# A change to a kernel

A Trainium2 kernel in Tile. Each change is traced through the code before it is run; then its result is given, and at the end why.

## The inputs

From the reference program:

~~~python
D_MODEL = 1024
BATCH = 1
SEQ = 256
DEPTH = 1
HEAD_DIM = 64
MIX_WIDTH = D_MODEL
FOX_WIDTH = MIX_WIDTH // 2
SB_WIDTH = MIX_WIDTH - FOX_WIDTH
N_FOX_HEADS = FOX_WIDTH // HEAD_DIM
N_SB_HEADS = SB_WIDTH // HEAD_DIM
IN_PROJ_WIDTH = 3 * FOX_WIDTH + 3 * SB_WIDTH + N_FOX_HEADS
Q_BLOCK = 128
N_MEM = 256
N_XATTN_HEADS = 4
XATTN_HEAD_DIM = D_MODEL // N_XATTN_HEADS
N_GROUPS = 4
EXPERTS_PER_GROUP = 4
N_EXPERTS = N_GROUPS * EXPERTS_PER_GROUP
TOP_K_IN_GROUP = 2
D_FF_EXPERT = D_MODEL // 4
EPS = 1e-6
DEPTH_2 = 2
GRID_W = 64
CTX_LEN = 256
GROUP_W = D_MODEL // N_GROUPS
A_HEADS = GROUP_W // HEAD_DIM
A_KV_HEADS = A_HEADS // 2
A_WINDOW = 128
BLK = 128
CONV_CH = GROUP_W
CONV_K = 31
C_HEADS = GROUP_W // HEAD_DIM
C_QK_DIM = HEAD_DIM // 2
C_V_DIM = HEAD_DIM
D_HEADS = GROUP_W // HEAD_DIM
NA_KH = 8
NA_KW = 16
FFN_HIDDEN = -(-8 * D_MODEL // (3 * 256)) * 256
IN_WIDTH = sum(PROJ_SIZES)
SPLIT_IDX = tuple(int(v) for v in np.cumsum(PROJ_SIZES)[:-1])
def setup_inputs(seed=0):
    out = dict(first_inputs(seed))
    for name, value in second_inputs(seed + 1).items():
        if name != "x":
            out[name + "_2"] = value
    return out
def setup_inputs(seed=0):
    import zlib
    import numpy as np
    out = dict(_drawn_inputs(seed))
    spreads = {}
    factors = {'norm_fox_out': 2.826,
     'norm_sb_out': 2.811,
     'norm_xattn': 8.0,
     'norm_mem': 8.0,
     'norm_ffn': 3.066,
     'b_router_group': 195.369,
     'b_router_expert': 6.523,
     'attn_sink_2': 34.484,
     'conv_b_2': 8.0,
     'conv_ln_g_2': 10.114,
     'conv_ln_b_2': 50.886,
     'diff_lq1_2': 8.0,
     'diff_lk1_2': 8.0,
     'diff_lq2_2': 7.302,
     'diff_lk2_2': 8.0,
     'diff_subln_g_2': 11.863,
     'na_rpb_2': 44.591,
     'norm_final': 7.928,
     'norm2_g_2': 3.949}
    for name, (base, spread) in spreads.items():
        noise = np.random.default_rng([zlib.crc32(name.encode()), seed]).standard_normal(out[name].shape)
        drawn = base * np.exp(spread * noise) if base else spread * noise
        out[name] = __import__('jax').numpy.asarray(drawn.astype(out[name].dtype))
    for name, factor in factors.items():
        out[name] = (out[name] * factor).astype(out[name].dtype)
    return out
~~~

## The kernel

This version passes the check below. Parts that the changes do not touch are left out, as marked.

~~~python
import math
import numpy as np
import concourse.bass as bass
import concourse.tile as tile
from concourse import mybir
F32 = mybir.dt.float32
F32R = mybir.dt.float32r
BF = mybir.dt.bfloat16
I32 = mybir.dt.int32
AF = mybir.ActivationFunctionType
ALU = mybir.AluOpType
AX = mybir.AxisListType
PS = bass.MemoryType.PSUM
P = 128
D = 1024
T = 256
KC = 8
NEG = -1e30
EPS = 1e-6
FF = 2816
# ... lines 21 to 26 stand in the diff
    i = np.arange(P)
    c = {}
    c["ident"] = (i[:, None] == i[None, :]).astype(np.float32)
# ... lines 30 to 52 left out
    dmask = np.tile(dm, (2, 4))
    def rope(dim):
# ... lines 55 to 64 left out
    cc, sc = rope(32)
    four = np.broadcast_to(np.array([4, 3, 2, 1], np.float32), (P, 4))
    slots = np.broadcast_to(np.arange(1, 65, dtype=np.float32), (P, 64))
    fold = (i[:, None] % 64 == np.arange(64)[None, :]).astype(np.float32)
    masks = np.concatenate([c["cmask"], c["lmask"], c["smask"], dmask], axis=1)
    adasel = (i[:, None] % 32 == np.arange(2)[None, :]).astype(np.float32)
    return np.concatenate([base, four, slots, fold, adasel, ca, sa, cc, sc, masks], axis=1)
NBASE = P * len(_CONST) + 134
NCONST = NBASE + 4 * T
# ... lines 74 to 84 left out
def _layout(inp):
# ... lines 86 to 92 left out
    def put(name, a):
        nonlocal off
        a = np.ascontiguousarray(a).reshape(P, -1)
        _SMALL[name] = (off, a.shape[1])
        off += a.shape[1]
        cols.append(a)
# ... lines 99 to 110 left out
    for l in range(2):
# ... lines 112 to 120 left out
        put(f"subln_{l}", np.tile(g["diff_subln_g_2"][l], 2))
# ... lines 122 to 130 left out
    gu = np.concatenate([g["w_exp_gate"][0], g["w_exp_up"][0]], axis=2).reshape(16, 2, 4, P, 512)
# ... lines 132 to 139 left out
    for l in range(2):
        out[f"w_ada_{l}"] = _pack(g["w_ada_2"][l], 256)
        out[f"w_in2_{l}"] = _pack(g["w_in_2"][l][:, pin], 256)
        out[f"w_out2_{l}"] = _pack(g["w_out_2"][l][pout], 256)
        out[f"w_g_{l}"] = _pack(g["w_gate_2"][l], 256)
        out[f"w_u_{l}"] = _pack(g["w_up_2"][l], 256)
# ... lines 146 to 152 stand in the diff
    def __init__(self, nc, tc, ins, out, small):
        self.nc, self.tc, self.ins, self.out, self.small_at = nc, tc, ins, out, small
        self.n_ev = 0
    cur = ""
    def mark(self, label):
        if label[:1] != "+":
            self.cur = label
        if self.marks is not None:
            self.marks.append((self.nc.next_id(), label))
    def sm(self, name, i=None, n=1):
        o, w = self.small_at[name]
        if i is None:
            return self.small[:, o:o + w]
        return self.small[:, o + i:o + i + n]
    def cst(self, name):
        i = _CONST.index(name)
        return self.const[:, i * P:(i + 1) * P]
    @staticmethod
    def kt(t, n=T):
        return t.rearrange("p (k n) -> p k n", n=n)
    def mm(self, ps, a, b, start, stop):
        self.nc.tensor.matmul(ps, a, b, start=start, stop=stop, skip_group_check=True)
    def bank(self, pool, name):
        return pool.tile([P, 512], F32, name=name)
    def act_pair(self, pool, n=KC, tag="x", w=T):
        return tuple(pool.tile([P, n, w], F32R, name=tag + s) for s in "hl")
    def evict(self, out, ps):
        self.n_ev += 1
        if self.n_ev % 2:
            self.nc.scalar.copy(out, ps)
        else:
            self.nc.vector.tensor_copy(out, ps)
    def split(self, hi, lo, src):
        self.nc.scalar.copy(hi, src)
        self.nc.vector.tensor_sub(lo, src, hi.bitcast(F32))
    def wtile(self, src, kc, cw):
        nc = self.nc
        w = []
        n = kc // 2 * cw
        for i in range(2):
            r = self.wraw.tile([P, 1024], F32, name="wraw")[:, :n]
            nc.sync.dma_start(r, src[:, i * n:i * n + n])
            hi = self.whi.tile([P, 1024], F32R, name="whi")
            lo = self.wlo.tile([P, 1024], F32R, name="wlo")
            nc.scalar.copy(hi[:, :n], r)
            nc.vector.tensor_sub(lo[:, :n], r, hi[:, :n].bitcast(F32))
            hv, lv = self.kt(hi[:, :n], cw), self.kt(lo[:, :n], cw)
            w += [(hv[:, k], lv[:, k]) for k in range(kc // 2)]
        return w
# ... lines 202 to 212 left out
        ps = self.bank(*(pool or (self.ps_mm, "mm")))
# ... lines 214 to 216 left out
        ps = self.bank(self.ps_mm, "mm")
# ... lines 218 to 222 left out
    def rstd(self, ps, inv):
        nc = self.nc
        a = self.st.tile([P, T], F32, name="rs_a")
        y = self.st.tile([P, T], F32, name="rs_y")
        u = self.st.tile([P, T], F32, name="rs_u")
        nc.scalar.activation(u, ps, AF.Ln, scale=inv, bias=self.eps)
        nc.scalar.activation(y, u, AF.Exp, scale=-0.5)
        nc.vector.tensor_scalar(a, ps, -0.5 * inv, -0.5 * EPS, op0=ALU.mult, op1=ALU.add)
        nc.vector.tensor_mul(u, a, y)
        nc.vector.tensor_mul(u, u, y)
        nc.vector.scalar_tensor_tensor(y, u, 1.5, y, op0=ALU.add, op1=ALU.mult)
        return y
    def sumsq(self, x, kc, lhs):
        nc = self.nc
        ps = self.bank(self.ps_t, "pt")[:, :T]
        for h in range(0, kc, 2):
            n = min(2, kc - h)
            sq = self.kt(self.sq.tile([P, 2 * T], F32, name="sq")[:, :n * T])
            nc.scalar.activation(sq, x[:, h:h + n], AF.Square)
            parts = [sq[:, i] for i in range(n)]
            if h + 2 < kc:
                red = self.sq.tile([P, T], F32, name="red")
                nc.vector.tensor_add(red, parts[0], parts[1])
                parts = [red]
            for i, p in enumerate(parts):
                self.mm(ps, lhs, p, h == 0 and i == 0, h + 2 >= kc and i == n - 1)
        return ps
    def norm(self, x, kc, gain, act, keep=None):
# ... lines 251 to 260 left out
    def norm_mod(self, x, gs, sh, act):
        nc = self.nc
        r = self.rstd(self.sumsq(x, KC, self.ones), 1.0 / D)
        for k in range(KC):
            y = self.yt.tile([P, T], F32, name="ym")
            hi, lo = act[0][:, k], act[1][:, k]
            nc.vector.scalar_tensor_tensor(y, x[:, k], gs(k), r, op0=ALU.mult, op1=ALU.mult)
            nc.scalar.activation(hi, y, AF.Identity, bias=sh(k))
            nc.vector.scalar_tensor_tensor(lo, y, sh(k), hi.bitcast(F32), op0=ALU.add, op1=ALU.subtract)
    def norm_out(self, x, gain):
        nc = self.nc
        r = self.rstd(self.sumsq(x, KC, self.ones), 1.0 / D)
        for k in range(KC):
            nc.vector.scalar_tensor_tensor(x[:, k], x[:, k], gain(k), r, op0=ALU.mult, op1=ALU.mult)
    def soft(self, ss, nk, sink=None, scale=1.0):
        nc = self.nc
        n = len(ss)
        nm = self.tiny.tile([P, 16], F32, name="nm")
        mx, sm, r, t = (nm[:, 4 * i:4 * i + n] for i in range(4))
        ps = []
# ... lines 281 to 298 left out
        ps = self.bank(self.ps_t, "pt")
        for j, b in enumerate(blocks):
            self.nc.tensor.transpose(ps[:, j * P:(j + 1) * P], b, self.cst("ident"))
# ... lines 302 to 315 left out
    def pv(self, po, qt, v, pT):
# ... lines 317 to 319 left out
    def run(self, stop=None):
        nc, tc = self.nc, self.tc
        from contextlib import ExitStack
        with ExitStack() as st:
# ... lines 324 to 332 left out
            self.ctx = k.tile([P, KC, T], F32, name="ctx")
            self.small = k.tile([P, self.ins["small"].shape[1]], F32, name="small")
            self.const = k.tile([P, NBASE], F32, name="const")
# ... lines 336 to 345 left out
            nc.vector.tensor_copy(self.constb[:, 0:P], self.cst("ident"))
            self.identb, self.cmask, self.lmask, self.smask = (self.constb[:, i * P:(i + 1) * P] for i in range(4))
            self.dmask = self.constb[:, 4 * P:]
            o = len(_CONST) * P
            self.four = self.const[:, o:o + 4]
            self.slots = self.const[:, o + 4:o + 68]
            self.fold = self.const[:, o + 68:o + 132]
            self.adasel = self.const[:, o + 132:o + 134]
# ... lines 354 to 387 stand in the diff
        for name, n in (("mm", 2), ("s", 3), ("t", 2), ("o", 1)):
            setattr(self, "ps_" + name, st.enter_context(self.tc.tile_pool(name=f"ps_{name}_{tag}", bufs=n, space=PS, **PSW)))
    def finish(self):
# ... lines 391 to 407 stand in the diff
        with tc.tile_pool(name="m1", bufs=1) as m:
            xn = self.act_pair(m)
            wf = self.kt(self.sm("w_f"), 8)
            pf = self.bank(self.ps_s, "s")
            def gates(h, y):
                for tt in range(2):
                    for k in range(2):
# ... lines 415 to 421 stand in the diff
            nc.scalar.activation(f[:, 1], f[:, 0], AF.Abs)
            nc.scalar.activation(f[:, 2], f[:, 1], AF.Exp, scale=-1.0)
            nc.scalar.activation(f[:, 1], f[:, 2], AF.Ln, bias=1.0)
            nc.vector.scalar_tensor_tensor(f[:, 3], f[:, 0], 0.0, f[:, 1], op0=ALU.min, op1=ALU.subtract)
            pc = self.bank(self.ps_t, "pt")
            self.mm(pc[0:8, 0:P], f[:, 3, 0:8], self.cst("tri"), True, True)
            self.mm(pc[0:8, P:2 * P], f[:, 3, 0:8], self.ones, False, False)
            self.mm(pc[0:8, P:2 * P], f[:, 3, 8:16], self.cst("tri"), False, True)
            ncT = m.tile([8, T], F32, name="ncT")
            nc.scalar.mul(ncT, pc[0:8, 0:T], -1.0)
            masks = self.wraw.tile([P, 1024], F32, name="wraw")
            nc.sync.dma_start(masks[:, 0:NMASK], self.ins["const"][:, NCONST:])
            nc.vector.tensor_copy(self.constb[:, P:], masks[:, 0:NMASK])
            oc = m.tile([P, KC, T], F32, name="oc")
            for side in range(2):
                self.mark("m1")
# ... lines 438 to 464 stand in the diff
        self.mark("fox")
        for c in range(2):
            po = self.bank(self.ps_o, "po")
            h = 4 * half + 2 * c
            for qt in range(2):
                nk = P * (qt + 1)
                ss = [self.bank(self.ps_s, "s")[:, :nk] for i in range(2)]
                for i, s in enumerate(ss):
                    bs = slice(64 * i, 64 * i + 64)
                    mm(s, q[bs, c, qt * P:qt * P + P], k[bs, c, :nk], True, False)
                for i, s in enumerate(ss):
                    mm(s, self.cst("ident")[0:8, h + i:h + i + 1].to_broadcast([8, P]), ncT[:, :nk], False, False)
                    mm(s[:, nk - P:nk], self.identb, self.cmask, False, True)
# ... lines 478 to 483 stand in the diff
        ntri = self.cst("ntri")
        self.mark("sb")
        for c in range(2):
            po = self.bank(self.ps_o, "po")
            pT = self.pt.tile([P, 2, 4, P], F32, name="pT").rearrange("p h n q -> p h (n q)")
            zs = [self.bank(self.ps_s, "s") for i in range(2)]
            for ks, qs, zc in ((0, 0, slice(0, T)), (P, P, slice(T, T + P))):
                for i, z in enumerate(zs):
                    bs = slice(64 * i, 64 * i + 64)
                    mm(z[:, zc], k[bs, c, ks:ks + P], q[bs, c, qs:T], ks == 0, False)
            for i, z in enumerate(zs):
# ... lines 495 to 500 left out
                nc.scalar.activation(a, a, AF.Ln, bias=1.0)
# ... lines 502 to 504 left out
                mm(z[:, T:384], ntri, sp[:, T:384], False, True)
                nc.scalar.activation(pT[:, i, 0:384], z[:, 0:384], AF.Exp)
            for j, w0, w1, o in ((0, 0, T, slice(0, T)), (1, T, 384, slice(P, T))):
# ... lines 508 to 518 stand in the diff
        self.mv = self.b1.tile([P, 2, D], F32, name="mv")
        for t in range(4):
            self.evict(self.mk[:, 2 * t:2 * t + 2], self.kt(self.fpair(self.wtile(self.ins["w_xkv"][t], KC, 256), mn)))
            yield
        for t in range(4):
            ps = self.tpair(self.wtile(self.ins["w_xkv"][4 + t], KC, 256), mn)
            self.evict(self.mv[:, :, t * T:(t + 1) * T], self.kt(ps))
            yield
    def xattn(self):
        nc, tc = self.nc, self.tc
        mm = self.mm
        self.mark("xa")
# ... lines 531 to 537 stand in the diff
            ox = self.act_pair(m)
            k, v = self.mk, self.mv
            self.mark("xatt")
            for h in range(4):
                pT = self.pt.tile([P, 2, 4, P], F32, name="pT").rearrange("p h n q -> p (h n q)")
                ss = [self.bank(self.ps_s, "s") for qt in range(2)]
                for qt, s in enumerate(ss):
                    for j in range(2):
                        mm(s[:, :T], q[:, 2 * h + j, qt * P:qt * P + P], k[:, 2 * h + j], j == 0, j == 1)
                ps, r = self.soft(ss, T, scale=0.0625)
                for qt, p in enumerate(ps):
                    nc.vector.tensor_scalar(p[:, :T], p[:, :T], r[:, qt:qt + 1], None, op0=ALU.mult)
                self.transp(pT[:, 0:512], [p[:, kc * P:kc * P + P] for kc in range(2) for p in ps])
                pT = self.kt(pT[:, 0:512])
                po = self.bank(self.ps_o, "po")
                for j in range(2):
# ... lines 554 to 563 stand in the diff
        nc = self.nc
        mm = self.mm
        self.mark("route")
        b1 = self.b1
        wr = self.kt(self.sm("w_router"), 20)
        ps = self.bank(self.ps_s, "s")
        self.xt = tuple(b1.tile([P, 2, D], F32R, name=nm) for nm in ("mk", "mv"))
        def use(h, y):
            for tt in range(2):
                for k in range(2):
                    mm(ps[:, tt * 20:tt * 20 + 20], y[:, k, tt * P:tt * P + P], wr[:, h + k],
                       tt == 0 and h + k == 0, h + k == KC - 1)
            pt = self.bank(self.ps_t, "pt")
            for tt in range(2):
                for k in range(2):
# ... lines 579 to 584 stand in the diff
        lg = r[:, :, 0:20]
        V.tensor_add(lg, self.kt(ps[:, 0:40], 20), self.sm("b_router").rearrange("p (o n) -> p o n", o=1).to_broadcast([P, 2, 20]))
        bc = lambda v, n=4: v.to_broadcast([P, 2, n])
# ... lines 588 to 590 left out
        def first_max(val, mx, oh, t1, t2):
            V.tensor_reduce(mx, val, axis=AX.X, op=ALU.max)
            V.tensor_tensor(t1, val, bc(mx), op=ALU.is_equal)
# ... lines 594 to 602 left out
        V.tensor_reduce(t2, t1, axis=AX.X, op=ALU.add)
# ... lines 604 to 614 left out
        V.tensor_scalar(t2, ex, 1.0, None, op0=ALU.add)
# ... lines 616 to 622 left out
        gate, sel = a(64, 16), a(80, 16)
        V.tensor_mul(cells(sel), grid(og, True), grid(o1, False))
        V.tensor_mul(cells(gate), grid(og, True), grid(t1, False))
        self.gate = b1.tile([P, 2, 16, 2], F32R, name="gate")
        V.tensor_copy(self.gate[:, :, :, 0], gate)
        V.tensor_sub(self.gate[:, :, :, 1], gate, self.gate[:, :, :, 0].bitcast(F32))
        ps = self.bank(self.ps_t, "pt")
# ... lines 630 to 641 left out
    def moe(self):
        nc, tc = self.nc, self.tc
        self.mark("moe")
        with tc.tile_pool(name="moe", bufs=1) as self.mp, tc.tile_pool(name="ps_y", bufs=1, space=PS, **PSW) as self.ps_y, \
                tc.tile_pool(name="ps_r", bufs=4, space=PS, **PSW) as self.ps_r:
            self.moe_round(0)
            most = nc.values_load(self.most[0:1, 0:1], min_val=0, max_val=T)
            with tc.If(most > 64):
                self.moe_round(1)
                with tc.If(most > 128):
                    self.moe_round(2)
                    with tc.If(most > 192):
                        self.moe_round(3)
        self.exp_tables()
    def moe_round(self, r):
        nc, mp = self.nc, self.mp
# ... lines 658 to 665 stand in the diff
            pos = mp.tile([P, 2, 16], F32, name="pos")
            V.tensor_scalar(pos, self.pos, -64.0 * r, None, op0=ALU.add)
        for tt in range(2):
            V.tensor_tensor(G[:, tt], pos[:, tt].rearrange("p (e o) -> p e o", o=1).to_broadcast([P, 16, 64]),
# ... lines 670 to 699 stand in the diff
            nc.gpsimd.tensor_copy(gd.rearrange("p t (h s) -> p t h s", h=2),
# ... lines 701 to 753 stand in the diff
            V.tensor_add(xs, xs, self.kt(yps[j]))
    def ada_prep(self):
        nc = self.nc
        c = self.sm("c")
        e = self.work.tile([P, 16], F32, name="cs_e")
        self.cs = self.keep.tile([P, KC, 32], F32, name="cs")
# ... lines 760 to 763 left out
    def ada_tiles(self):
        nc = self.nc
        mm = self.mm
        for l in range(2):
            for t in range(24):
                yield
                ps = self.bank(self.ps_mm, "mm")
                row = self.work.tile([P, T], F32, name="adarow", bufs=1)
                for h in range(2):
                    raw = self.kt(self.wraw.tile([P, 1024], F32, name="wraw"))
                    nc.sync.dma_start(raw, self.kt(self.ins[f"w_ada_{l}"][t])[:, 4 * h:4 * h + 4])
                    for g in range(4):
                        mm(ps[32 * g:32 * g + 32, 0:T], self.cs[:, 4 * h + g], raw[:, g], h == 0, h == 1)
                self.evict(row, ps[:, 0:T])
                pf = self.bank(self.ps_t, "pt")
# ... lines 779 to 781 left out
                b = self.sm(f"b_ada_{l}", c0, 2)
                a = self.ada[l][t // 4][:, c0 % 8:c0 % 8 + 2]
                up = lambda v: v.rearrange("p (c o) -> p c o", o=1).to_broadcast([P, 2, 2])
                nc.vector.tensor_add(a, pf[:, 0:4].rearrange("p (c s) -> p c s", s=2), up(b))
                if t // 4 in (1, 4):
                    g = self.sm(f"norm{1 if t // 4 == 1 else 2}_{l}", c0 % 8, 2)
                    nc.vector.scalar_tensor_tensor(a, a, 1.0, up(g), op0=ALU.add, op1=ALU.mult)
    def ad(self, l, which, s):
        return lambda c: self.ada[l][which][:, c, s:s + 1]
    def kv_tiles(self, pool, tag):
        kv = {}
        kv["ka"] = pool.tile([P, 1, T], F32, name=tag + "ka")
        kv["va"] = pool.tile([P, 2, P], F32, name=tag + "va")
        for g in "cd":
            kv["k" + g] = pool.tile([P, 2, T], F32, name=tag + "k" + g)
            kv["v" + g] = pool.tile([P, 2, T], F32, name=tag + "v" + g)
        return kv
    def ctx_chain(self):
# ... lines 800 to 815 stand in the diff
                o = res[:, 2 * t + c]
# ... lines 817 to 851 stand in the diff
        res = [(self.x, 0), (self.ctx, 1)][:2 - l]
        n = T * len(res)
        with tc.tile_pool(name=f"ffn{l}", bufs=1) as m:
            act = self.act_pair(m, w=n)
# ... lines 856 to 868 stand in the diff
                        else:
                            ps += [self.bank(pool, b) for c in range(2)]
                            self.fgemm(ps, w, act)
                    for i in range(len(pg)):
                        s = self.work.tile([P, 512], F32, name="silu")
                        nc.scalar.activation(s, pg[i], AF.Silu)
                        nc.vector.tensor_mul(s, s, pu[i])
                        k = 2 // len(pg)
                        sl = slice(cp + i * k, cp + i * k + k)
                        self.split(hh[:, sl], hl[:, sl], self.kt(s, n))
                for oc in range(8):
                    w = self.wtile(self.ins[f"w_d_{l}{hf}"][oc], nc_, P)
                    ps = self.bank(self.ps_mm, "mm")
                    self.fgemm([ps[:, :n]], w, (hh, hl))
# ... lines 883 to 904 stand in the diff
        act = streams[0][0]
        roped = streams[0][2]
        nk = T * len(kvs)
        def qproj(t, scale, which):
            q = m.tile([P, 2, T], F32, name=tag + "q", bufs=2)
            ps = self.fpair(W(t), act)
            if roped and which is not None:
                self.rope(q, ps, scale, which)
# ... lines 913 to 927 left out
        def scores(q, g, c, rows, qt, more=None):
            ss = [self.bank(self.ps_s, "s") for _ in rows]
            kc = 0 if g == "a" else c
            more = more or (lambda i: ())
# ... lines 932 to 945 left out
        acc = m.tile([P, 2, T], F32, name=tag + "acc")
        nc.vector.memset(ub[:, :, 0:15], 0.0)
        nc.vector.memset(ub[:, :, T + 15:T + 30], 0.0)
        e = self.work.tile([P, 512], F32, name="silu")
# ... lines 950 to 961 left out
        lam = m.tile([P, 8], F32, name=tag + "lam")
# ... lines 963 to 975 left out
        yield
        for c in range(2):
            po = self.bank(self.ps_o, "po")
            for qt in range(2):
                ps, r = self.soft(scores(q, "c", c, [slice(b, b + 32) for b in range(0, P, 32)], qt), nk)
                for i in range(0, 4, 2):
                    p0, p1 = ps[i][:, :nk], ps[i + 1][:, :nk]
# ... lines 983 to 993 stand in the diff
        w = W(1)
        for a, kv, rp, _ in streams:
            ps = self.fpair(w, a)
            vaf = self.work.tile([P, 512], F32, name="silu")[:, :T]
            self.evict(vaf, ps[:, T:2 * T])
            if rp:
                self.rope(kv["ka"], ps, 1.0, 0)
# ... lines 1001 to 1003 left out
        yield
        q = qproj(0, 0.125, 0)
        yield
        for c in range(2):
            po = self.bank(self.ps_o, "po")
            for qt in range(2):
                o = P * (1 - qt)
# ... lines 1011 to 1018 stand in the diff
        q = qproj(7, 0.125, None)
        yield
        vproj(9, "d")
        yield
        self.mark(tag + "LN")
        ps = self.bank(self.ps_t, "pt")
        for c in range(2):
            mm(ps[:, :T], self.ones, acc[:, c], c == 0, c == 1)
        mu = self.sq.tile([P, T], F32, name="red")
        nc.scalar.mul(mu, ps[:, :T], 1.0 / 256)
        for c in range(2):
            nc.vector.tensor_sub(acc[:, c], acc[:, c], mu)
        r = self.rstd(self.sumsq(acc, 2, self.ones), 1.0 / 256)
        for c in range(2):
            nc.vector.tensor_mul(acc[:, c], acc[:, c], r)
            nc.vector.tensor_scalar(acc[:, c], acc[:, c], self.sm(f"conv_ln_g_{l}", c), self.sm(f"conv_ln_b_{l}", c),
# ... lines 1035 to 1055 stand in the diff
        nc.scalar.activation(out, out, AF.Exp)
        nc.scalar.activation(out, out, AF.Ln, bias=1.0)
        nc.scalar.activation(out, out, AF.Exp, scale=-1.0)
def kernel(**inputs):
    import concourse.bacc as _bacc
    from concourse.bass_utils import run_bass_kernel_spmd as _run
    arrays = _layout(inputs)
    nc = _bacc.Bacc("TRN2", target_bir_lowering=False, num_devices=1, dynamic_dma_scratch_size=1024)
    ins = {k: nc.dram_tensor(f"in_{k}", v.shape, mybir.dt.from_np(v.dtype), kind="ExternalInput").ap() for k, v in arrays.items()}
# ... lines 1065 to 1071 left out
~~~

## The check

Each version is built for the chip and then run in the instruction-level simulator with its race detector on. The run must end, and the outputs must be finite and agree with the reference within bounds. A version can fail by a data race, a semaphore race, a deadlock, NaN or inf, wrong values, a read of memory that it has not written, or a refusal by the build. The simulator fills memory that was never written with NaN and refuses most reads of bytes that still belong to an earlier tile. Tile gives a tile its slot at its first write; tiles of one tag take their slots in the order in which the code first writes them, while other ready work may be reordered; a deadlock over slots is found when the kernel is built.

## Change 1, to the kernel above

~~~diff
--- before.py
+++ after.py
@@ -21,6 +21,9 @@
 NF = FF // P
 LATE = 1500
 PSW = dict(reuse_waits="tile")
+PLAN = {"n0": "aaaa", "q00": "a", "k00": "a", "v00": "ammmmm", "q01": "a", "k01": "a", "v01": "ammmmm", "q10": "a", "k10": "a", "v10": "acc",
+        "q11": "a", "k11": "a", "v11": "acc", "o": "aa", "x": "cc", "h3": "cccc", "r": "ccccc", "n1": "aa", "y0": "aaaa",
+        "y0.13": "aaaaaaaaaa", "F0": "aaaa", "F0.4": "aa", "F0.8": "aa", "y1": "aaaaaa"}
 FSPLIT = (((0, 8), (8, 8), (16, 6)), ((0, 12), (12, 10)))
 _CONST = ["ident", "ntri", "tri", "perm_a", "perm_c", "blk64"]
 def _constants():
@@ -146,7 +149,7 @@
         for i, (c0, n) in enumerate(FSPLIT[l]):
             out[f"w_d_{l}{i}"] = _pack(g["w_down_2"][l][c0 * P:(c0 + n) * P], P)
         b = g["na_rpb_2"][l][:, dr, dc]
-        out[f"rpb_{l}"] = np.ascontiguousarray(b.reshape(4, 2, P, T).transpose(2, 0, 1, 3)).reshape(P, 8 * T)
+        out[f"rpb_{l}"] = np.ascontiguousarray(b.reshape(2, 2, 2, P, T).transpose(3, 0, 2, 1, 4)).reshape(P, 8 * T)
     return out
 class Net:
     marks = None
@@ -354,34 +357,36 @@
             self.ada = [[k.tile([P, KC, 2], F32, name=f"ada{l}{i}") for i in range(6)] for l in range(2)]
             self.exp_tables()
             self.ada_prep()
-            self.gens = {"ada": self.ada_tiles()}
-            with tc.tile_pool(name="b1", bufs=1) as self.b1:
-                with ExitStack() as ps:
-                    self.cc = ps.enter_context(tc.tile_pool(name="cc", bufs=1))
-                    self.psum(ps, "a")
-                    self.gens["mem"] = self.mem_kv()
-                    self.gens["ctx"] = self.ctx_chain()
-                    self.mixer1()
-                    if stop == "mix":
+            self.gens = {"a": self.ada_tiles()}
+            with tc.tile_pool(name="cc", bufs=1) as self.cc:
+                with tc.tile_pool(name="b1", bufs=1) as self.b1:
+                    with ExitStack() as ps:
+                        self.psum(ps, "a")
+                        self.gens["m"] = self.mem_kv()
+                        self.gens["c"] = self.ctx_chain()
+                        self.mixer1()
+                        if stop == "mix":
+                            return self.finish()
+                        self.xattn()
+                        if stop == "xattn":
+                            return self.finish()
+                        self.route()
+                    self.moe()
+                    if stop == "moe":
                         return self.finish()
-                    self.xattn()
-                    if stop == "xattn":
-                        return self.finish()
-                    self.route()
-                    self.run_all("ctx")
-                self.moe()
-                if stop == "moe":
-                    return self.finish()
-            self.psum(st, "b")
-            self.rp = pool("rope", 1)
-            self.rope_t = self.rp.tile([P, 4, T], F32, name="rope_t")
-            nc.sync.dma_start(self.rope_t, self.kt(self.ins["const"][:, NBASE:NCONST]))
-            self.norm_out(self.x, lambda c: self.sm("norm_final", c))
-            self.fill("ada", 5)
-            for l in range(2):
-                self.layer(l, stop)
-                if stop and stop.startswith(f"l{l}"):
-                    return self.finish()
+                self.psum(st, "b")
+                self.norm_out(self.x, lambda c: self.sm("norm_final", c))
+                self.at("n1")
+                self.mix(0)
+            if stop == "l0mix":
+                return self.finish()
+            self.ffn(0)
+            if stop == "l0x":
+                return self.finish()
+            self.mix(1)
+            if stop == "l1mix":
+                return self.finish()
+            self.ffn(1)
             self.norm_out(self.x, lambda c: self.sm("final_g", c))
             self.finish()
     def psum(self, st, tag):
@@ -391,17 +396,14 @@
         self.nc.sync.dma_start(self.kt(self.out), self.x)
     def exp_tables(self):
         self.nc.scalar.preload_act_table_set("natural_log_exp_and_others")
-    def fill(self, name, n):
-        g = self.gens[name]
-        self.mark("+" + name)
-        for _ in range(n):
-            try:
-                next(g)
-            except StopIteration:
-                break
+    def at(self, site):
+        for g in PLAN.get(site, ""):
+            self.fill(g, 1)
+    def fill(self, g, n=10 ** 6):
+        self.mark({"a": "+ada", "m": "+mem", "c": "+ctx"}[g])
+        for _, _ in zip(range(n), self.gens[g]):
+            pass
         self.mark(self.cur)
-    def run_all(self, name):
-        self.fill(name, 10 ** 6)
     def mixer1(self):
         nc, tc = self.nc, self.tc
         self.mark("m1")
@@ -415,7 +417,7 @@
                         self.mm(pf[:, tt * 8:tt * 8 + 8], y[:, k, tt * P:tt * P + P], wf[:, h + k],
                                 tt == 0 and h + k == 0, h + k == KC - 1)
             self.norm(self.x, KC, lambda c: self.sm("norm_mix", c), xn, gates)
-            self.fill("ada", 4)
+            self.at("n0")
             f = m.tile([P, 4, 16], F32, name="f")
             for tt in range(2):
                 nc.vector.tensor_add(f[:, 0, tt * 8:tt * 8 + 8], pf[:, tt * 8:tt * 8 + 8], self.sm("b_forget"))
@@ -438,27 +440,28 @@
                 W = lambda i: self.wtile(self.ins["w_in"][side * 6 + i], KC, 256)
                 for half in range(2):
                     q, kk, v = (m.tile([P, 2, T], F32, name=nm, bufs=2) for nm in "qkv")
+                    sh = f"{side}{half}"
                     nc.scalar.mul(q, self.kt(self.fpair(W(half), xn)), 0.125)
-                    self.fill("ada", 1)
+                    self.at("q" + sh)
                     self.evict(kk, self.kt(self.fpair(W(2 + half), xn)))
-                    self.fill("ada", 1)
+                    self.at("k" + sh)
                     self.evict(v, self.kt(self.tpair(W(4 + half), xn)))
-                    self.fill("ada", 1)
-                    self.fill(*(("ctx", 3) if side else ("mem", 5)))
+                    self.at("v" + sh)
                     (self.fox if side == 0 else self.stick)(q, kk, v, oc[:, side * 4:side * 4 + 4], ncT, half)
-            self.fill("ctx", 2)
+            self.fill("m")
             self.mark("m1out")
             mx = self.act_pair(m)
             for side in range(2):
                 s = slice(side * 4, side * 4 + 4)
                 self.norm(oc[:, s], 4, lambda c: self.sm("norm_out", side * 4 + c), (mx[0][:, s], mx[1][:, s]))
-            self.fill("ada", 2)
+            self.at("o")
             self.proj_add("w_out", mx)
     def proj_add(self, name, act):
         for t in range(4):
             ps = self.fpair(self.wtile(self.ins[name][t], KC, 256), act)
             xs = self.x[:, 2 * t:2 * t + 2]
             self.nc.vector.tensor_add(xs, xs, self.kt(ps))
+            self.at(f"{name}{t}")
     def fox(self, q, k, v, oc, ncT, half):
         nc = self.nc
         mm = self.mm
@@ -478,6 +481,7 @@
                 pT = self.weigh(*self.soft(ss, nk), qt + 1)
                 self.pv(po, qt, [[v[:, j, c * P + b:c * P + b + 64] for b in (0, 64)] for j in range(qt + 1)], pT)
             self.evict(oc[:, 2 * half + c], po[:, 0:T])
+            self.at(f"f{half}{c}")
     def stick(self, q, k, v, oc, ncT, half):
         nc = self.nc
         mm = self.mm
@@ -508,11 +512,12 @@
                 for i in range(2):
                     mm(po[64 * i:64 * i + 64, o], v[:, j, c * P + 64 * i:c * P + 64 * i + 64], pT[:, i, w0:w1], j == 0, j == 1)
             self.evict(oc[:, 2 * half + c], po[:, 0:T])
+            self.at(f"s{half}{c}")
     def mem_kv(self):
         nc = self.nc
         mem = self.b1.tile([P, KC, T], F32, name="mk")
         nc.sync.dma_start(mem, self.kt(self.ins["mem"]))
-        mn = self.act_pair(self.b1, tag="f")
+        mn = self.act_pair(self.cc, tag="f")
         self.norm(mem, KC, lambda c: self.sm("norm_mem", c), mn)
         yield
         self.mk = self.b1.tile([P, KC, T], F32, name="mk")
@@ -531,7 +536,7 @@
         with tc.tile_pool(name="xa", bufs=1) as m:
             xn = self.act_pair(m)
             self.norm(self.x, KC, lambda c: self.sm("norm_xattn", c), xn)
-            self.fill("ctx", 2)
+            self.at("x")
             q = m.tile([P, KC, T], F32, name="q")
             for t in range(4):
                 self.evict(q[:, 2 * t:2 * t + 2], self.kt(self.fpair(self.wtile(self.ins["w_xq"][t], KC, 256), xn)))
@@ -554,10 +559,8 @@
                     for kc in range(2):
                         mm(po[:, j * T:(j + 1) * T], v[:, kc, h * T + j * P:h * T + j * P + P], pT[:, kc], j == 0 and kc == 0, kc == 1)
                 s = slice(2 * h, 2 * h + 2)
-                o = self.kt(self.work.tile([P, 512], F32, name="silu"))
-                self.evict(o, self.kt(po))
-                self.split(ox[0][:, s], ox[1][:, s], o)
-            self.fill("ctx", 4)
+                self.split(ox[0][:, s], ox[1][:, s], self.kt(po))
+                self.at(f"h{h}")
             self.mark("xo")
             self.proj_add("w_xo", ox)
     def route(self):
@@ -579,6 +582,7 @@
                     nc.tensor.transpose(pt[:, tt * T + k * P:tt * T + k * P + P], y[:, k, tt * P:tt * P + P], self.cst("ident"))
             self.split(self.xt[0][:, :, h * P:h * P + T], self.xt[1][:, :, h * P:h * P + T], self.kt(pt))
         self.norm(self.x, KC, lambda c: self.sm("norm_ffn", c), None, use)
+        self.at("r")
         V = nc.vector
         r = b1.tile([P, 2, 128], F32, name="route")
         a = lambda o, n=4: r[:, :, o:o + n]
@@ -658,8 +662,6 @@
         mm = self.mm
         V = nc.vector
         rot = lambda: self.bank(self.ps_r, "r")
-        ident = mp.tile([P, P], F32R, name="identr")
-        V.tensor_copy(ident, self.cst("ident"))
         G = mp.tile([P, 2, 16, 64], F32R, name="G")
         pos = self.pos
         if r:
@@ -670,30 +672,33 @@
                             self.slots.rearrange("p (o s) -> p o s", o=1).to_broadcast([P, 16, 64]), op=ALU.is_equal)
         yps = [self.bank(self.ps_y, f"y{j}") for j in range(4)]
         gs = mp.tile([P, 16], F32, name="gs")
+        def raws(src):
+            out = []
+            for i in range(2):
+                raw = self.wraw.tile([P, 1024], F32, name="wraw")
+                nc.sync.dma_start(raw, src[:, i * 1024:i * 1024 + 1024])
+                out.append(raw)
+            return out
         def gather(g):
-            pool, nms = (self.b1, ("fh", "fl")) if g % 2 == 0 else (mp, ("xg0", "xg1"))
-            out = []
-            for half in range(2):
-                xg = pool.tile([P, 4, 512], F32R, name=nms[half])
-                for k in range(4):
-                    ps = rot()
-                    c = (4 * half + k) * P
+            xg = mp.tile([P, KC, T], F32, name="xg", bufs=2)
+            for k in range(0, KC, 2):
+                ps = rot()
+                for i in range(2):
+                    c = (k + i) * P
                     for hl in range(2):
                         for tt in range(2):
-                            mm(ps[:, hl * T:hl * T + T], self.xt[hl][:, tt, c:c + P], G[:, tt, 4 * g:4 * g + 4],
-                               hl == 0 and tt == 0, tt == 1)
-                    self.evict(xg[:, k].rearrange("p (e h s) -> p h e s", e=4, h=2), ps.rearrange("p (h e s) -> p h e s", h=2, e=4))
-                out += [xg[:, k].rearrange("p (e c) -> p e c", e=4) for k in range(4)]
-            return out
+                            mm(ps[:, i * T:i * T + T], self.xt[hl][:, tt, c:c + P], G[:, tt, 4 * g:4 * g + 4],
+                               i == 0 and hl == 0 and tt == 0, hl == 1 and tt == 1)
+                self.evict(xg[:, k:k + 2], self.kt(ps))
+            return xg
         def up(e, xg):
-            e4 = e % 4
             pg = rot()
-            w = self.wtile(self.ins["w_egu"][e, 0], 4, 512) + self.wtile(self.ins["w_egu"][e, 1], 4, 512)
-            for k, (wh, wl) in enumerate(w):
-                mm(pg, xg[k][:, e4], wh, k == 0, False)
-                mm(pg, xg[k][:, e4], wl, False, k == KC - 1)
+            w = raws(self.ins["w_egu"][e, 0]) + raws(self.ins["w_egu"][e, 1])
+            for k in range(KC):
+                h = 64 * (k % 2)
+                mm(pg[h:h + 64], xg[:, k, (e % 4) * 64:(e % 4) * 64 + 64], self.kt(w[k // 2], 512)[:, k % 2], k < 2, k >= KC - 2)
             gu = self.work.tile([P, 512], F32, name="silu")
-            nc.scalar.copy(gu, pg)
+            self.evict(gu, pg)
             return gu
         def mid(e, gu):
             gd = mp.tile([P, 2, P], F32R, name="gd", bufs=2)
@@ -701,53 +706,53 @@
                                   G[:, :, e].bitcast(F32).rearrange("p t (o s) -> p t o s", o=1).to_broadcast([P, 2, 2, 64]))
             pS = rot()
             for tt in range(2):
-                mm(pS[:, tt * P:tt * P + P], gd[:, tt], ident, tt == 0, True)
-                mm(pS[:, T:T + 2], gd[:, tt], self.gate[:, tt, e], False, tt == 1)
+                nc.tensor.transpose(pS[:, tt * P:tt * P + P], gd[:, tt].bitcast(F32), self.cst("ident"))
+            for tt in range(2):
+                mm(pS[:, T:T + 2], gd[:, tt], self.gate[:, tt, e], tt == 0, tt == 1)
             S = mp.tile([P, T], F32R, name="S", bufs=2)
             self.evict(S, pS[:, 0:T])
             V.tensor_reduce(gs[:, e:e + 1], pS[:, T:T + 2], axis=AX.X, op=ALU.add)
             pt = rot()
             for c in range(4):
-                mm(pt[:, c * 64:c * 64 + 64], gu[:, c * P:c * P + P], self.fold, c == 0, True)
-            s = mp.tile([P, P], F32, name="sl", bufs=2)
-            hid = mp.tile([P, 2, 2, 64], F32R, name="hid", bufs=2)
-            nc.scalar.activation(s, pt[:, 0:P], AF.Silu)
-            V.tensor_mul(s, s, pt[:, P:2 * P])
-            self.split(hid[:, :, 0], hid[:, :, 1], self.kt(s, 64))
+                nc.tensor.transpose(pt[:, c * P:c * P + P], gu[:, c * P:c * P + P], self.cst("ident"))
+            pv = pt.rearrange("p (c h s) -> p c h s", h=2, s=64)
+            half = mp.tile([P, 4, 64], F32, name="half")
+            s = mp.tile([P, 4, 64], F32, name="sl")
+            nc.scalar.copy(half, pv[:, :, 0])
+            V.tensor_add(s, half, pv[:, :, 1])
+            hid = mp.tile([P, 2, 64], F32, name="hid", bufs=2)
+            nc.scalar.activation(hid, s[:, 0:2], AF.Silu)
+            V.tensor_mul(hid, hid, s[:, 2:4])
             return S, hid
         def down(e, hid):
-            w = self.wtile(self.ins["w_ed"][e], 2, D)
-            out = []
-            for half in range(2):
-                hs = slice(half * 512, half * 512 + 512)
-                pd = rot()
-                for c, (wh, wl) in enumerate(w):
-                    hc = hid[:, c].rearrange("p h s -> p (h s)")
-                    mm(pd, hc, wh[:, hs], c == 0, False)
-                    mm(pd, hc, wl[:, hs], False, c == 1)
-                oh = mp.tile([P, 512], F32R, name="oh", bufs=2)
-                ol = mp.tile([P, 512], F32R, name="ol", bufs=2)
-                nc.scalar.mul(oh, pd, gs[:, e:e + 1])
-                V.scalar_tensor_tensor(ol, pd, gs[:, e:e + 1], oh.bitcast(F32), op0=ALU.mult, op1=ALU.subtract)
-                out.append((oh, ol))
-            return out
+            w = raws(self.ins["w_ed"][e])
+            pd = rot()
+            for c in range(2):
+                for h in range(2):
+                    mm(pd[64 * h:64 * h + 64], hid[:, c], w[c][:, h * 512:h * 512 + 512], c == 0, c == 1)
+            oh = mp.tile([P, 512], F32R, name="oh", bufs=2)
+            ol = mp.tile([P, 512], F32R, name="ol", bufs=2)
+            nc.scalar.mul(oh, pd, gs[:, e:e + 1])
+            V.scalar_tensor_tensor(ol, pd, gs[:, e:e + 1], oh.bitcast(F32), op0=ALU.mult, op1=ALU.subtract)
+            return oh, ol
         def scatter(e, S, out):
-            for half, (oh, ol) in enumerate(out):
-                for k in range(4):
-                    y = yps[2 * half + k // 2][:, (k % 2) * T:(k % 2) * T + T]
-                    mm(y, oh[:, k * P:k * P + P], S, e == 0 and k % 2 == 0, False)
-                    mm(y, ol[:, k * P:k * P + P], S, False, e == 15)
+            for k in range(4):
+                for i, o in enumerate(out):
+                    for h in range(2):
+                        hs = slice(64 * h, 64 * h + 64)
+                        mm(yps[2 * h + k // 2][:, (k % 2) * T:(k % 2) * T + T], o[hs, k * P:k * P + P], S[hs],
+                           e == 0 and k % 2 == 0 and i == 0, e == 15 and i == 1)
         xg, gus, mids = {0: gather(0)}, {}, {}
-        for e in range(18):
+        for e in range(17):
             if e < 16:
                 gus[e] = up(e, xg[e // 4])
-            if 1 <= e <= 16:
+            if e:
                 out = down(e - 1, mids[e - 1][1])
             if e < 16:
                 if e % 4 == 1 and e < 12:
                     xg[e // 4 + 1] = gather(e // 4 + 1)
                 mids[e] = mid(e, gus[e])
-            if 1 <= e <= 16:
+            if e:
                 scatter(e - 1, mids[e - 1][0], out)
         for j in range(4):
             xs = self.x[:, 2 * j:2 * j + 2]
@@ -800,16 +805,16 @@
         self.kvc = self.kv_tiles(self.keep, "c")
         nc = self.nc
         nc.sync.dma_start(self.ctx, self.kt(self.ins["ctx"]))
-        act = self.act_pair(self.b1, tag="f")
+        act = self.act_pair(self.cc, tag="f")
         self.norm_mod(self.ctx, self.ad(0, 1, 1), self.ad(0, 0, 1), act)
         yield
         ycat = self.cc.tile([P, KC, T], F32, name="ycat")
-        yield from self.mixer2(0, self.cc, [(act, self.kvc, False, True)], [self.kvc], ycat, "+")
-        mx = self.act_pair(self.b1, tag="f")
-        yield from self.out2(0, ycat, mx, self.ctx, 1)
-    def out2(self, l, ycat, mx, res, s):
+        yield from self.mixer2(0, self.cc, [(act, self.kvc, False, True)], [self.kvc], lambda k, n, v: self.evict(ycat[:, k:k + n], v), "+")
+        mx = self.act_pair(self.cc, tag="f")
         for k in range(0, KC, 2):
             self.split(mx[0][:, k:k + 2], mx[1][:, k:k + 2], ycat[:, k:k + 2])
+        yield from self.out2(0, mx, self.ctx, 1)
+    def out2(self, l, mx, res, s):
         for t in range(4):
             ps = self.fpair(self.wtile(self.ins[f"w_out2_{l}"][t], KC, 256), mx)
             for c in range(2):
@@ -817,35 +822,31 @@
                 self.nc.vector.scalar_tensor_tensor(o, ps[:, c * T:(c + 1) * T], self.ad(l, 2, s)(2 * t + c), o,
                                                     op0=ALU.mult, op1=ALU.add)
             yield
-    def layer(self, l, stop):
+    def mix(self, l):
         nc, tc = self.nc, self.tc
         self.mark("n1")
         with tc.tile_pool(name=f"l{l}", bufs=1) as lp:
+            self.rope_t = lp.tile([P, 4, T], F32, name="rope_t")
+            nc.sync.dma_start(self.rope_t, self.kt(self.ins["const"][:, NBASE:NCONST]))
+            act = self.act_pair(lp)
+            self.norm_mod(self.x, self.ad(l, 1, 0), self.ad(l, 0, 0), act)
+            kvx = self.kv_tiles(lp, "x")
+            streams = [(act, kvx, True, True)]
+            if l:
+                act_c = self.act_pair(lp, tag="c")
+                self.norm_mod(self.ctx, self.ad(l, 1, 1), self.ad(l, 0, 1), act_c)
+                self.kvc = self.kv_tiles(self.keep, "c")
+                streams += [(act_c, self.kvc, False, False)]
+            self.at(f"y{l}")
+            mx = self.act_pair(lp, tag="m")
+            put = lambda k, n, v: self.split(mx[0][:, k:k + n], mx[1][:, k:k + n], v)
+            for i, _ in enumerate(self.mixer2(l, lp, streams, [kvx, self.kvc], put, "")):
+                self.at(f"y{l}.{i}")
+            self.mark("wout2")
+            for i, _ in enumerate(self.out2(l, mx, self.x, 0)):
+                self.at(f"w{l}.{i}")
             if l == 0:
-                act = self.act_pair(lp)
-                self.norm_mod(self.x, self.ad(l, 1, 0), self.ad(l, 0, 0), act)
-                kvx = self.kv_tiles(lp, "x")
-                streams = [(act, kvx, True, True)]
-            else:
-                act = self.act_pair(lp)
-                act_c = self.act_pair(lp, tag="c")
-                self.norm_mod(self.x, self.ad(l, 1, 0), self.ad(l, 0, 0), act)
-                self.norm_mod(self.ctx, self.ad(l, 1, 1), self.ad(l, 0, 1), act_c)
-                kvx = self.kv_tiles(lp, "x")
-                self.kvc = self.kv_tiles(self.keep, "c")
-                streams = [(act, kvx, True, True), (act_c, self.kvc, False, False)]
-            self.fill("ada", 4)
-            ycat = lp.tile([P, KC, T], F32, name="ycat")
-            for _ in self.mixer2(l, lp, streams, [kvx, self.kvc], ycat, ""):
-                pass
-            self.fill("ada", 10)
-            self.mark("wout2")
-            mx = self.act_pair(lp)
-            for _ in self.out2(l, ycat, mx, self.x, 0):
-                pass
-        if stop == f"l{l}mix":
-            return
-        self.ffn(l)
+                self.fill("c")
     def ffn(self, l):
         nc, tc = self.nc, self.tc
         self.mark("ffn")
@@ -856,13 +857,14 @@
             for r, s in res:
                 ts = slice(s * T, s * T + T)
                 self.norm_mod(r, self.ad(l, 4, s), self.ad(l, 3, s), (act[0][:, :, ts], act[1][:, :, ts]))
-            self.fill("ada", 4)
+            self.at(f"F{l}")
             for hf, (c0, nc_) in enumerate(FSPLIT[l]):
                 hh, hl = self.act_pair(m, FSPLIT[l][0][1], "h", n)
                 for cp in range(0, nc_, 2):
                     t = (c0 + cp) // 2
                     pg, pu = [], []
                     for ps, nm, pool, b in ((pg, "w_g", self.ps_mm, "mm"), (pu, "w_u", self.ps_s, "s")):
+                        self.at(f"F{l}.{t}" if nm == "w_g" else "")
                         w = self.wtile(self.ins[f"{nm}_{l}"][t], KC, 256)
                         if n == T:
                             ps.append(self.fpair(w, act, (pool, b)))
@@ -883,22 +885,20 @@
                     for r, s in res:
                         o = r[:, oc]
                         nc.vector.scalar_tensor_tensor(o, ps[:, s * T:s * T + T], self.ad(l, 5, s)(oc), o, op0=ALU.mult, op1=ALU.add)
-                if l == 0:
-                    self.fill("ada", 2)
         self.exp_tables()
     def rope(self, dst, ps, scale, which):
         nc = self.nc
         nch = dst.shape[1]
         n = nch * T
         cos, sin = (self.rope_t[:, i:i + 1].to_broadcast([P, nch, T]) for i in (2 * which, 2 * which + 1))
-        raw = self.rp.tile([P, 512], F32, name="rope", bufs=2)[:, :n]
+        raw = self.work.tile([P, 512], F32, name="silu")[:, :n]
         nc.scalar.mul(raw, ps[:, :n], scale)
         pr = self.bank(self.ps_t, "pt")
         self.mm(pr[:, :n], self.cst("perm_c" if which else "perm_a"), raw, True, True)
         nc.vector.tensor_mul(dst, self.kt(raw), cos)
         nc.vector.tensor_mul(self.kt(raw), self.kt(pr[:, :n]), sin)
         nc.vector.tensor_add(dst, dst, self.kt(raw))
-    def mixer2(self, l, m, streams, kvs, ycat, tag):
+    def mixer2(self, l, m, streams, kvs, put, tag):
         nc = self.nc
         mm = self.mm
         W = lambda t: self.wtile(self.ins[f"w_in2_{l}"][t], KC, 256)
@@ -983,11 +983,12 @@
                     nc.vector.tensor_scalar(p1, p1, r[:, i + 1:i + 2], lam[:, 2:3], op0=ALU.mult, op1=ALU.mult)
                     nc.vector.scalar_tensor_tensor(p0, p0, r[:, i:i + 1], p1, op0=ALU.mult, op1=ALU.subtract)
                 self.pv(po, qt, values("c", c), self.weigh(ps[0::2], None, nk // P))
-                yield
-            o = ycat[:, 4 + c]
-            self.evict(o, po[:, 0:T])
-            rr = self.rstd(self.sumsq(ycat[:, 4 + c:5 + c], 1, self.cst("blk64")), 1.0 / 64)
-            nc.vector.scalar_tensor_tensor(o, o, lam[:, 3:4], rr, op0=ALU.mult, op1=ALU.mult)
+            o = self.kt(self.yt.tile([P, T], F32, name="ym"))
+            self.evict(o, self.kt(po[:, 0:T]))
+            rr = self.rstd(self.sumsq(o, 1, self.cst("blk64")), 1.0 / 64)
+            nc.vector.scalar_tensor_tensor(o[:, 0], o[:, 0], lam[:, 3:4], rr, op0=ALU.mult, op1=ALU.mult)
+            put(4 + c, 1, o)
+            yield
         self.mark(tag + "A")
         sink = m.tile([P, 4], F32, name=tag + "sink")
         nc.vector.tensor_scalar(sink, self.sm(f"sink_{l}"), -1.0, None, op0=ALU.mult)
@@ -1011,8 +1012,8 @@
                 more = (lambda i: [(slice(o, o + P), self.identb, self.lmask if qt else self.cmask)]) if roped else None
                 ps, r = self.soft(scores(q, "a", c, heads, qt, more), nk, (self.sm(f"sink_{l}")[:, c::2], sink[:, c::2]))
                 self.pv(po, qt, values("a", c), self.weigh(ps, r, nk // P))
-                yield
-            self.evict(ycat[:, c], po[:, 0:T])
+            put(c, 1, self.kt(po[:, 0:T]))
+            yield
         self.mark(tag + "D")
         kproj(8, "d", None)
         yield
@@ -1035,21 +1036,21 @@
                                     op0=ALU.mult, op1=ALU.add)
         e = self.work.tile([P, 512], F32, name="silu")
         self.sigmoid(e, acc.rearrange("p c t -> p (c t)"))
-        nc.vector.tensor_mul(ycat[:, 2:4], acc, self.kt(e))
+        nc.vector.tensor_mul(acc, acc, self.kt(e))
+        put(2, 2, acc)
         self.mark(tag + "D")
         for c in range(2):
             po = self.bank(self.ps_o, "po")
-            if roped:
-                bias = m.tile([P, 4, T], F32, name="bias")
-                nc.sync.dma_start(bias, self.kt(self.ins[f"rpb_{l}"])[:, 4 * c:4 * c + 4])
             for qt in range(2):
                 more = None
                 if roped:
-                    more = lambda i: [(slice(0, T), self.cst("ident"), bias[:, 2 * i + qt]), (slice(0, T), self.identb, self.dmask)]
+                    bias = m.tile([P, 2, T], F32, name="bias")
+                    nc.sync.dma_start(bias, self.kt(self.ins[f"rpb_{l}"])[:, 4 * c + 2 * qt:4 * c + 2 * qt + 2])
+                    more = lambda i: [(slice(0, T), self.cst("ident"), bias[:, i]), (slice(0, T), self.identb, self.dmask)]
                 ps, r = self.soft(scores(q, "d", c, heads, qt, more), nk)
                 self.pv(po, qt, values("d", c), self.weigh(ps, r, nk // P))
-                yield
-            self.evict(ycat[:, 6 + c], po[:, 0:T])
+            put(6 + c, 1, self.kt(po[:, 0:T]))
+            yield
     def sigmoid(self, out, x):
         nc = self.nc
         nc.vector.tensor_scalar(out, x, -1.0, 40.0, op0=ALU.mult, op1=ALU.min)
~~~

### Trace

1. The hunks, in order.
- `PLAN`, `at`, `fill`: generator steps are keyed by site; keys "a", "m", "c".
- `rpb_{l}` is repacked as (p, c, qt, i, t).
- `run`: `cc` encloses `b1` and lives through `mix(0)`; the ctx chain spans both `psum` sets.
- `mem_kv`, `ctx_chain`: tag "f" moves to `cc`.
- `xattn`: `split` reads `po` directly.
- `moe_round`: `identr` goes; F32 `xg`; raw F32 weights; half-partition matmuls in `up`, `down`; transposes in `mid`; `scatter` slices 64 rows into `yps`.
- `mix`, `ffn`, `rope`, `mixer2`: `put` replaces `ycat`; yields move; `bias` is per `qt`; `raw` takes tag "silu".

2. Is an ada slice read before it is written? `ada_tiles` yields first, so N calls complete N−1 tiles; `zip(range(1), gen)` advances once per call.
- In `mixer1`: 4+3+3+3+3+2 = 18 calls. The first "c" (`v10`) follows call 13: tiles 0..11, so `ada[0][0..2]`. `norm_mod` needs indices 0, 1 and `out2` index 2.
- "n1" gives 20, "y0" 24, "y0.13" 34 if that index is reached. `ffn(0)` reads `ada[0][5]`, tiles 20..23, after "F0": at least 28 calls.
- "F0", "F0.4", "F0.8" give 42: layer 1 tiles 0..16; `mix(1)` first needs 0..7. "y1" gives 48: tiles 0..22. Tile 23 needs call 49; `at("F1")` has no entry.
- Recount: mixer1 18, n1 2, y0 4, y0.13 10, F0 4, F0.4 2, F0.8 2, y1 6 sum to 48. The old code, with the same generator: 4+12+2 = 18, +5 = 23, layer 0: 4+10+4+3×2 = 24 gives 47, layer 1: 4 more ahead of `mixer2`. It passed 49.
- `at(f"F{l}.{t}")` runs with t = (c0+cp)//2 = 0..10, so t = 4 and 8 fire once each. A key collision remains: `proj_add` calls `f"{name}{t}"`, "w_out0".. and "w_xo0"..; `fox` "f00"; `stick` "s00"; none is in `PLAN`. `at(f"h{h}")` gives only "c".
- `ffn` keys for l = 1 are "F1", "F1.t": absent. In `mix(1)`: "y1.i", "w1.i": absent. `fill("m")` and `fill("c")` drain other generators only.

3. The call count against the generator, by hand. Call 1 stops at the `yield` of (l=0, t=0). Call 2 runs body (0,0) and stops at (0,1). Call 25 runs body (0,23) and stops at (1,0). Call 48 runs body index 46, which is (1,22), and stops at the `yield` of (1,23). Body (1,23) is never traced. It writes `a = self.ada[l][t // 4][:, c0 % 8:c0 % 8 + 2]` with t // 4 = 5. The line defining `c0` is left out; four tiles of two columns cover the eight chunks of `ada[1][5]`, so only three of four column pairs are written.

`ffn(1)` reads `self.ad(l, 5, s)(oc)` for `oc in range(8)`, that is `ada[1][5][:, oc, 0:1]`. Two of those eight chunks have no writer. The tile exists and has a slot through bodies 20..22, so the read falls on bytes never written. Left-out lines hold some yields of `mixer2`; if index 13 is not reached the count drops to 38 and the gap only widens. No printed line drains "a". This read is certain if the run reaches it.

4. Do earlier ada reads hold in layer 0? `ffn(0)` starts with `norm_mod` on `ada[0][3]`, `[4]`, tiles 12..19: 24 calls complete 0..22. `mix(0)` needs 0..11. Closed by the counts.

5. `scatter`: `yps[2*h + k//2]`, with `h` innermost. For k = 0, i = 0: h = 0 writes `yps[0]` from rows 0..63, h = 1 writes `yps[2]` from rows 64..127. For k = 2: `yps[1]`, `yps[3]`. Each bank is written by one row tile only, which avoids the collision that the Trainium skill's page "PSUM — Partial Sum Buffer" gives for two row tiles in one bank. `start` is true once per bank (e = 0, k even, i = 0); the odd-k columns find cleared bits and overwrite. `S` has both halves equal because `gd` duplicates `G`; `pd[64h:]` holds output columns h·512.., matching chunk 4h+k.

6. `up` and `down`: outputs at partitions 0 and 64 are different quadrants, each opened by its own `start` (k < 2; c == 0). `w[k // 2]` holds chunks 2j, 2j+1 of 512 columns, and four raws cover k = 0..7. The halves carry even and odd k sums; after the transposes `pv[:, c, h]` is summed over h. `s[:, 0:2]` is gate, `s[:, 2:4]` is up. `V.tensor_add(s, half, pv[:, :, 1])` has one PSUM input. Four `wraw` slots live in sequence: each is released after its two matmuls, so no cycle shows.

7. `mid`: the transposes come first, then the gate matmul with `start` at tt = 0 clears bits but leaves the transposed data in columns 0..255; tt = 1 adds. `gs` repeats over both halves, as `pd` needs. `gather` has one `start` per bank and adds hi and lo in place. `xg` with `bufs=2`: group 1 is gathered at e = 1, group 2 at e = 5, after group 0's last read at e = 3.

8. Does the ctx chain hold a PSUM tile across the pool change? Yields now follow `put`, so `po` (one buffer) is consumed before any yield. Step counts: 2+2+2+4+5 = 15 before `moe`, the rest in `fill("c")` ending `mix(0)`. The `v00` and `v01` steps total 10 against 9 yields, so in trace order `mn` is done before `ctx_chain` rewrites tag "f". In `mix(0)`, `kvs` includes `self.kvc`, so ctx `kd`, `vd` must be written before group D reads them; which step 15 reaches depends on left-out yields. The SBUF total with `cc` beside `l0` cannot be formed.

9. `split` from `po`: a ScalarE read then a VectorE read that depends on `hi`, so ordered. `bias` index 4c+2qt+i matches the repack (c, qt, i). In `rope`, `raw` shares "silu" with `vaf`, evicted earlier and read in left-out lines; the slot count is not printed.

10. Weighing. Space and slot counts could stop the build, but nothing printed shows it. The MoE rewrite closes on its flags and indices. The certain fault is step 3: `ada[1][5]` lacks its last column pair when `ffn(1)` reads it as a pointer scalar. The forecast is a read of memory never written; NaN in the output is the alternative form.

Verdict before the run: it reads memory that it has not written, or goes out of bounds (chance of passing: 7 in 100).

### Result

The version read memory that it had not written, or went out of bounds.

~~~text
RuntimeError: Attempt to read data for sbuf tensor ada15_113 (id: 24) accessed memory that's uninitialized
~~~

## Trying a fix

Step 3 found it: the tensor `ada15_113` is `ada[1][5]`, whose last column pair waits for call 49, while `PLAN` supplies 48. One more "a" at "y1" supplies that call, before `ffn(1)`; "F1" would need a new entry. "m" and "c" are drained by `fill`.

~~~diff
--- before.py
+++ after.py
@@ -24,5 +24,5 @@
 PLAN = {"n0": "aaaa", "q00": "a", "k00": "a", "v00": "ammmmm", "q01": "a", "k01": "a", "v01": "ammmmm", "q10": "a", "k10": "a", "v10": "acc",
         "q11": "a", "k11": "a", "v11": "acc", "o": "aa", "x": "cc", "h3": "cccc", "r": "ccccc", "n1": "aa", "y0": "aaaa",
-        "y0.13": "aaaaaaaaaa", "F0": "aaaa", "F0.4": "aa", "F0.8": "aa", "y1": "aaaaaa"}
+        "y0.13": "aaaaaaaaaa", "F0": "aaaa", "F0.4": "aa", "F0.8": "aa", "y1": "aaaaaaa"}
 FSPLIT = (((0, 8), (8, 8), (16, 6)), ((0, 12), (12, 10)))
 _CONST = ["ident", "ntri", "tri", "perm_a", "perm_c", "blk64"]
~~~

Call 49 runs body (1,23) and ends the generator, so all eight chunks of `ada[1][5]` are written before `ffn(1)`. The patch adds no new tile tag, only one more turn of the slots that the six calls before it at "y1" use. The remaining risk is a fault that the stop hid: wrong values or a race in `ffn(1)` or the rewritten experts. The reported tensor is read only in `ffn(1)`, so most of the program probably ran already. Chance of passing: 90 in 100.

The patched version passed the check.

The run confirms that one more "a" at "y1" closes the fault and that the rest of the rewrite passes; the patched version was not run on a chip. It cures the fault and gives up no part of the change. The supply ends exactly at call 49, with no spare. `self.fill("a")` before `self.ffn(1)` would drain the generator whatever the table holds. That "last column pair" names the missing chunks rests on the left-out `c0`.

## Why change 1 failed

The rule comes from the code: `ada_tiles` has `yield` at the head of its loop, so N advances trace at most N−1 of its 48 bodies, and a body that is not traced gives the program no instruction. Before the change, the `fill("ada", 4)` in `layer` at l = 1 exhausted the generator ahead of `mixer2` and `ffn(1)`.

The code settles the chip case (not run): no instruction writes those scalars, so stale SBUF bytes would scale two chunks, likely 6 and 7, of the last FFN update of `self.x`.

The trace in hindsight. Step 3 decided it, on the count of step 2; that count and step 3 hold. The remark in step 2 that a key collision remains is false: the keys it lists all differ from one another, and, as it says itself, none of them is in `PLAN`.

Step 3 rested on a left-out line for `c0`, and it left open whether the yields of `mixer2` reach index 13. The message settles that "y0.13" fired: with 38 calls an earlier layer 1 tile would be named. Steps 8 and 9 left open the SBUF total, the "silu" slot count and the ctx `kd`, `vd` writes before group D. The version built, and the patched version differs from it only by one letter in `PLAN`, so its pass closes these points and bears out steps 5 to 7 in the simulator. The trace named no second fault, and none showed.

To carry over. When the calls that advance a tracing generator are moved into a table, sum them per generator and compare with the bodies needed at each reader, adding one call where `yield` precedes the body. Check also whether any line drains that generator before its last reader.
